# A change to a kernel

A Trainium2 kernel in raw Bass. Each change is traced through the code before it is run; then its result is given, and at the end why.

## The inputs

From the reference program:

~~~python
D_MODEL = 1024
BATCH = 1
SEQ = 256
DEPTH = 2
MEM_LEN = 256
ATTN_HEADS = 8
ATTN_WIDTH = D_MODEL // 2
ATTN_HEAD_DIM = ATTN_WIDTH // ATTN_HEADS
POOL_GROUPS = 4
POOL_WIDTH = D_MODEL // 4
POOL_GROUP_DIM = POOL_WIDTH // POOL_GROUPS
POOL_WINDOWS = (2, 4, 8, 16)
CONV_GROUPS = 4
CONV_WIDTH = D_MODEL // 4
CONV_K = 3
MIX_WIDTH = ATTN_WIDTH + POOL_WIDTH + CONV_WIDTH
IN_SPLIT_WIDTHS = (ATTN_WIDTH, ATTN_WIDTH, ATTN_WIDTH, POOL_WIDTH, CONV_WIDTH, CONV_WIDTH, CONV_WIDTH)
IN_PROJ_WIDTH = sum(IN_SPLIT_WIDTHS)
DILATED_BRANCHES = ((128, 1), (512, 4), (2048, 16))
MAX_WINDOW = 2048
Q_BLOCK = 128
NEG_INF = -1e30
REL_BUCKETS = 32
REL_MAX_DIST = 128
XATTN_HEADS = 4
XATTN_HEAD_DIM = 128
XATTN_WIDTH = XATTN_HEADS * XATTN_HEAD_DIM
D_FF_DENSE = 2816
N_EXPERTS = 8
TOP_K = 2
D_FF_EXPERT = 3584
N_DENSE = (DEPTH + 1) // 2
N_MOE = DEPTH // 2
EPS = 1e-6
kernel_name = "hybrid_dilated_pool_conv_moe_trunk"
_drawn_inputs = setup_inputs
def setup_inputs(seed: int = 0) -> dict:
    key = jax.random.key(seed)
    ks = jax.random.split(key, 24)
    f32 = jnp.float32
    def w(k, shape, fan_in):
        return jax.random.normal(k, shape, f32) * (fan_in ** -0.5)
    def gain(k, shape):
        return 1.0 + 0.02 * jax.random.normal(k, shape, f32)
    return {
        "x": jax.random.normal(ks[0], (BATCH, SEQ, D_MODEL), f32),
        "mem": jax.random.normal(ks[1], (BATCH, MEM_LEN, D_MODEL), f32),
        "rel_bias": 0.5 * jax.random.normal(ks[2], (REL_BUCKETS, ATTN_HEADS), f32),
        "mem_norm_g": gain(ks[3], (D_MODEL,)),
        "mix_norm_g": gain(ks[4], (DEPTH, D_MODEL)),
        "w_in": w(ks[5], (DEPTH, D_MODEL, IN_PROJ_WIDTH), D_MODEL),
        "conv_w": w(ks[6], (DEPTH, CONV_K, CONV_WIDTH), CONV_K),
        "pool_w": w(ks[7], (DEPTH, POOL_GROUPS, POOL_GROUP_DIM, POOL_GROUP_DIM), POOL_GROUP_DIM),
        "pool_scale": gain(ks[8], (DEPTH, POOL_WIDTH)) + 0.1 * jax.random.normal(ks[9], (DEPTH, POOL_WIDTH), f32),
        "w_out": w(ks[10], (DEPTH, MIX_WIDTH, D_MODEL), MIX_WIDTH),
        "xattn_norm_g": gain(ks[11], (DEPTH, D_MODEL)),
        "wq_x": w(ks[12], (DEPTH, D_MODEL, XATTN_WIDTH), D_MODEL),
        "wkv_x": w(ks[13], (DEPTH, D_MODEL, 2 * XATTN_WIDTH), D_MODEL),
        "wo_x": w(ks[14], (DEPTH, XATTN_WIDTH, D_MODEL), XATTN_WIDTH),
        "ffn_norm_g": gain(ks[15], (DEPTH, D_MODEL)),
        "w13_dense": w(ks[16], (N_DENSE, D_MODEL, 2 * D_FF_DENSE), D_MODEL),
        "w2_dense": w(ks[17], (N_DENSE, D_FF_DENSE, D_MODEL), D_FF_DENSE),
        "router_w": w(ks[18], (N_MOE, D_MODEL, N_EXPERTS), D_MODEL),
        "w13_moe": w(ks[19], (N_MOE, N_EXPERTS, D_MODEL, 2 * D_FF_EXPERT), D_MODEL),
        "w2_moe": w(ks[20], (N_MOE, N_EXPERTS, D_FF_EXPERT, D_MODEL), D_FF_EXPERT),
        "final_norm_g": gain(ks[21], (D_MODEL,)),
    }
def setup_inputs(seed=0):
    import zlib
    import numpy as np
    out = dict(_drawn_inputs(seed))
    spreads = {}
    factors = {'mem_norm_g': 4.799, 'xattn_norm_g': 8.0, 'final_norm_g': 7.555, 'ffn_norm_g': 3.043}
    for name, (base, spread) in spreads.items():
        noise = np.random.default_rng([zlib.crc32(name.encode()), seed]).standard_normal(out[name].shape)
        drawn = base * np.exp(spread * noise) if base else spread * noise
        out[name] = __import__('jax').numpy.asarray(drawn.astype(out[name].dtype))
    for name, factor in factors.items():
        out[name] = (out[name] * factor).astype(out[name].dtype)
    return out
~~~

## The kernel

This version passes the check below. Parts that the changes do not touch are left out, as marked.

~~~python
from contextlib import ExitStack
import numpy as np
import concourse.bass as bass
from concourse import mybir
F32, F32R, I32, BF16 = mybir.dt.float32, mybir.dt.float32r, mybir.dt.int32, mybir.dt.bfloat16
ACT = mybir.ActivationFunctionType
ALU = mybir.AluOpType
AX = mybir.AxisListType
P = 128
D = 1024
KD = D // P
T = 256
NT = T // P
DEPTH = 2
EPS = 1e-6
HEADS, DH = 8, 64
PAIRS = HEADS // 2
# ... lines 18 to 20 left out
XHEADS, XDH = 4, 128
XSCALE = XDH ** -0.5
# ... lines 23 to 26 left out
OVER = 6
# ... lines 28 to 111 left out
class Chain:
    def __init__(self, eng, sem):
        self.eng, self.sem, self.n = eng, sem, 0
    def step(self, ins):
        ins.then_inc(self.sem, 1)
        self.n += 1
        return ins
    def wait(self):
        self.eng.wait_ge(self.sem, self.n)
    def link(self, ins):
        self.step(ins)
        self.wait()
# ... lines 124 to 162 left out
def _build(nc, io, ctx):
# ... lines 164 to 170 left out
    def sem(name):
        if name not in sems:
            sems[name] = ctx.enter_context(nc.semaphore(name))
        return sems[name]
# ... lines 175 to 183 left out
    yT_hi = sb("yT_hi", [P, KD, T], F32R)
    yT_lo = sb("yT_lo", [P, KD, T], F32R)
    g_row = sb("g_row", [P, D])
    bias = sb("bias", [P, HEADS, T])
    qk = sb("qk", [P, 2, PAIRS, T])
    v = sb("v", [P, NT, 512])
    probT = sb("probT", [P, 2, 512])
    prob = sb("prob", [P, 2, 512])
    conv_u = sb("conv_u", [P, 2, T + 2])
    pool_u = sb("pool_u", [P, 2, T + 2])
    pool_a = sb("pool_a", [P, 2, T + 16])
    pool_b = sb("pool_b", [P, 2, T + 16])
    pool_inv = sb("pool_inv", [P, 2, T])
# ... lines 197 to 205 left out
    mx = sb("mx", [P, 4, NT])
    nmx = sb("nmx", [P, 4, NT])
    den = sb("den", [P, NT, HEADS])
    rden = sb("rden", [P, NT, HEADS])
# ... lines 210 to 224 left out
    shifted = sb("shifted", [P, 2, NT, OVER])
    offs = sb("offs", [P, OVER])
# ... lines 227 to 229 left out
    S = prob[:, 0, 0:NT * P].rearrange("p (t r) -> p t r", t=NT)
    bank = [ctx.enter_context(nc.psum_tensor(f"bank{i}", [P, 512], F32)) for i in range(8)]
# ... lines 232 to 234 left out
    earlier = pool_u[:, 0, 0:NE * NE].rearrange("p (a b) -> p a b", a=NE)
    over_earlier = pool_b[:, 0, 64:64 + NE * NE].rearrange("p (a b) -> p a b", a=NE)
    number = pool_u[:, 0, 128:128 + OVER * NE].rearrange("p (k e) -> p k e", k=OVER)
    beyond = pool_u[:, 0, 176:176 + OVER * NE].rearrange("p (k e) -> p k e", k=OVER)
# ... lines 239 to 245 left out
    ident = mats[:, 0, :]
    before = counts[:, 0, :]
    ones = counts[:, 1, :]
    spare = probT
    iota = mats[:, 3, :]
    xn_flat = xn[:, :, :].rearrange("p t d -> p (t d)")
    qk_flat = qk[:, :, :, :].rearrange("p a b t -> p (a b t)")
    x_tiles = [x[:, t, :] for t in range(NT)]
    mem_tiles = [qk[:, a, :, :].rearrange("p b t -> p (b t)") for a in range(NT)]
    table = probT[0:BUCKETS + 1, 0, 0:SKEW_W]
    skew_rows = probT[0:HEADS, 1, 0:SKEW_W]
    conv_c = xn_flat[:, 1536:2048].rearrange("p (b t) -> p b t", b=2)
# ... lines 258 to 264 stand in the diff
    slots += [over_at(f"slot_{name}", [P, UNIT], at[name])[:, :] for name in ("bias", "qk", "xT_lo", "memT_lo", "memT_hi")]
    for n in range(SPLIT):
        s = units_from(layer_stream_units(DEPTH)).split(n)
        for name in ("w_hi", "w_lo"):
            slots.append(over_at(f"slot_{name}{s}", [P, UNIT], at[name] + s * UNIT * 4)[:, :])
    slots += [over_at(f"slot_{name}", [P, UNIT], at[name])[:, :] for name in ("yT_hi", "yT_lo", "xT_hi")]
    assert len(slots) == RING
    mid_x = over_at("mid_x", [P, KD, MID], at["v"])
    hT = over_at("hT", [P, 2, 3, P], at["v"] + 3072)
    few_x = over_at("few_x", [P, KD, FEW], at["v"] + 6144)
    places = over_at("places", [P, NT, P], at["prob"] + 1024, BF16)
    hidden = over_at("hidden", [P, 3 * P], at["prob"] + 2048)
    pool_at = (at["conv_u"] + 63) // 64 * 64
    last_y = over_at("last_y", [P, 512], pool_at)
    plain_xT = over_at("plain_xT", [P, KD, T], at["xT_hi"])
    row_gate = offs[:, 0:1]
    y_hi = over_at("y_hi", [P, 6 * P], pool_at, F32R)
    y_lo = over_at("y_lo", [P, 6 * P], pool_at + 3072, F32R)
    spread = over_at("spread", [P, 4, T], pool_at + 6144, F32R)
    assert pool_at + 10240 <= at["pool_inv"] + 2048
    over_y_hi = over_at("over_y_hi", [P, 6 * P], at["yT_hi"], F32R)
# ... lines 286 to 291 stand in the diff
    def used(eng, st, u):
        eng.wait_ge(sem("unit_used"), st.upto(u) + 2 * SPLIT)
    def hold(eng, name, count):
        eng.wait_ge(sem(name), count)
        eng.sem_inc(sem("held"), 1)
    @block.sync
    def _(sp):
        def load(st, u, src, width=UNIT):
            hold(sp, f"free{st.slot(u)}", st.freed(u))
            sp.dma_start(raw[:, st.slot(u), 0:width], src).then_inc(sem(f"raw{st.slot(u)}"), 16)
        for t in range(NT):
            sp.dma_start(x_tiles[t], io["x"][0, t * P:(t + 1) * P, :]).then_inc(sem(f"x_in{t}"), 16)
        sp.dma_start(g_row[:, :], io["mix_norm_g"][0].rearrange("(o d) -> o d", o=1).broadcast_to([P, D]))\
            .then_inc(sem("first_gain_in"), 16)
        sp.dma_start(ident, io["mats"][:, 0, :]).then_inc(sem("ident_in"), 16)
        for l in range(DEPTH):
            st = layer_stream(l)
            for u in range(LAYER_UNITS):
                load(st, u, io["layer_units"][l, u])
                if l == 0 and u == RAW - 1:
                    sp.wait_ge(sem("skew_rows"), 1)
                    sp.dma_start(skew.ap(), skew_rows.unsqueeze(1).broadcast_to([HEADS, SKEW_P, SKEW_W]))\
                        .then_inc(sem("skew_out"), 16)
                    sp.wait_ge(sem("skew_out"), 16)
                    for a in range(0, P, SKEW_P):
                        sp.dma_start(bias[a:a + SKEW_P, :, :],
                                     bass.AP(skew, P - 1 - a, [[SKEW_W - 1, SKEW_P], [SKEW_P * SKEW_W, HEADS], [1, T]]))\
# ... lines 319 to 323 left out
        last = layer_stream(DEPTH - 1)
# ... lines 325 to 327 left out
        room += [("logits", DEPTH * HEADS), ("xlogits_mm", DEPTH * XHEADS), unit_done(17)] + [unit_done(19)] * 2
# ... lines 329 to 345 left out
        with sp.If(n_items > NE):
            with sp.Fori(0, OVER) as k:
# ... lines 348 to 357 left out
        for t in range(NT):
            for half in range(2):
                s = slice(half * 512, (half + 1) * 512)
                sp.wait_ge(sem("xn_ready"), 4 * (3 * DEPTH + 1) + 2 * t + half + 1)
# ... lines 362 to 399 left out
    def _(act):
        def hi(st, u, which=(0, 1), free=None):
            act.wait_ge(sem(f"raw{st.slot(u)}"), st.landed(u))
            n = UNIT // 2
            for half in which:
                act.wait_ge(sem("unit_used"), st.upto(*free) + 2 * SPLIT if free else st.upto(u, half))
                act.activation(w_hi[:, st.split(u), half, :], raw[:, st.slot(u), half * n:(half + 1) * n], ACT.Copy)\
                    .then_inc(sem("unit_hi"), 1)
# ... lines 408 to 420 left out
        def guess(m, t):
# ... lines 422 to 426 left out
            act.activation(r0[:, t:t + 1], lnv[:, t:t + 1], ACT.Exp, scale=-0.5).then_inc(sem("rstd_guess"), 1)
# ... lines 428 to 432 left out
        def plain_turned(m, t, b):
            act.wait_ge(sem("xT_mm"), m * 4 + 2 * t + 1)
            act.activation(plain_xT[:, 0:4, t * P:(t + 1) * P], banks4(b), ACT.Copy).then_inc(sem("lower_xT"), 1)
# ... lines 436 to 447 left out
        def silu_tiles(width, tiles, g_bank, scales=None):
            for t in range(tiles):
                act.activation(hid[:, t, 0:width], bank[g_bank + t][:, 0:width], ACT.Silu,
                               scale=1.0 if scales is None else scales[:, t:t + 1]).then_inc(sem("silu"), 1)
# ... lines 452 to 468 left out
        for l in range(DEPTH):
            l1 = l + 1
# ... lines 471 to 473 left out
            for t in range(NT):
                act.activation(v[:, t, :], bank[t][:, :], ACT.Copy).then_inc(sem("v_sb"), 1)
# ... lines 476 to 487 left out
            for b in range(2):
                act.activation(qk[:, 0, 2 * b:2 * b + 2, :], bank[4 + b][:, :].rearrange("p (c t) -> p c t", c=2),
                               ACT.Copy, scale=DH ** -0.5).then_inc(sem("q_sb"), 1)
            hi(st, 6)
            hi(st, 7)
            def exps(p):
                for h in (2 * p, 2 * p + 1):
                    act.wait_ge(sem("logits"), l * HEADS + h + 1)
                    for t, (a, b) in enumerate(((0, P), (P, 3 * P))):
                        act.activation(probs[h % 4][:, a:b], probs[h % 4][:, a:b], ACT.Exp, bias=nmx[:, h % 4, t:t + 1],
                                       accum_out=den[:, t, h:h + 1]).then_inc(sem("exp"), 1)
            def weigh(p):
                act.wait_ge(sem("rden"), l * PAIRS + p + 1)
                for h in (2 * p, 2 * p + 1):
                    for t, (a, b) in enumerate(((0, P), (P, 3 * P))):
                        act.activation(probs[h % 4][:, a:b], probs[h % 4][:, a:b], ACT.Copy, scale=rden[:, t, h:h + 1])\
                            .then_inc(sem("weighed"), 1)
            def heads_hi(n):
                act.wait_ge(sem("pv_mm"), l * PAIRS + 2 * n + 2)
                act.activation(yT_hi[:, 2 * n:2 * n + 2, :], bank[4 + n][:, :].rearrange("p (k t) -> p k t", k=2), ACT.Copy)\
# ... lines 508 to 513 left out
            act.activation(pool_u[:, :, 2:], bank[2][:, :].rearrange("p (b t) -> p b t", b=2), ACT.Copy)\
                .then_inc(sem("u_sb"), 1)
            act.activation(conv_c, bank[3][:, :].rearrange("p (b t) -> p b t", b=2), ACT.Copy)\
# ... lines 517 to 522 left out
            act.wait_ge(sem("pool_mm"), l1)
            act.wait_ge(sem("params_in"), l * 48 + 64)
            for b in range(2):
                act.activation(yT_hi[:, 4 + b, :], bank[5][:, b * T:(b + 1) * T], ACT.Copy, scale=pool_s[:, b:b + 1])\
# ... lines 527 to 534 left out
            act.wait_ge(sem("conv_y"), l1)
            act.activation(yT_hi[:, 6:8, :], conv_y, ACT.Copy).then_inc(sem("conv_hi"), 1)
# ... lines 537 to 543 left out
            for b in range(2):
                act.activation(qk[:, 1, 2 * b:2 * b + 2, :], bank[6 * b][:, :].rearrange("p (c t) -> p c t", c=2),
                               ACT.Copy).then_inc(sem("xk_sb"), 1)
            hi(st, 18)
            hi(st, 19)
            used(act, st, 17)
            for b in range(2):
                act.activation(qk[:, 0, 2 * b:2 * b + 2, :], bank[1 + 6 * b][:, :].rearrange("p (c t) -> p c t", c=2),
                               ACT.Copy).then_inc(sem("xq_sb"), 1)
            hi(st, 20)
            if l == DEPTH - 1:
                act.wait_ge(sem("mats_in"), 16)
# ... lines 556 to 581 stand in the diff
                squares_of_sum(m, n, 0, 1, spare)
                guess(m, 0)
                squares_of_sum(m, n, 1, 0, spare)
                plain_turned(m, 0, 4)
                squares_of_sum(m, n, 1, 1, spare)
                plain_turned(m, 1, 6)
                guess(m, 1)
                for t in range(NT):
                    act.wait_ge(sem("rms"), NT + t + 1)
                    act.activation(xn[:, t, :], xn[:, t, :], ACT.Copy, scale=rstd[:, t:t + 1]).then_inc(sem("rows_normed"), 1)
# ... lines 592 to 638 left out
        def rows_in(i, many, first_rows=False):
            if many:
                for b in range(2):
# ... lines 642 to 645 left out
                    last = act.activation(mid_x[:, 4 * b:4 * b + 4, :],
                                          bank[6 + b][:, 0:4 * MID].rearrange("p (k r) -> p k r", k=4), ACT.Copy)
                    if b == 1 or first_rows:
                        last.then_inc(sem("rows_in"), 1)
            else:
                act.wait_ge(sem("gather_mm"), i + 2)
                act.activation(few_x[:, :, :], bank[6][:, :].rearrange("p (k r) -> p k r", k=KD), ACT.Copy)\
# ... lines 653 to 675 left out
        for t in range(NT):
            act.activation(top[:, 2, t:t + 1], top[:, 1, t:t + 1], ACT.Exp, scale=rstd[:, t:t + 1]).then_inc(sem("top_exp"), 1)
# ... lines 678 to 689 left out
        act.activation(last_y[:, :], bank[4][:, :], ACT.Copy, scale=row_gate).then_inc(sem("last_y"), 1)
# ... lines 691 to 708 left out
    def _(dve):
        c = Chain(dve, sem("dve_step"))
        def lo(st, u, which=(0, 1)):
            n = UNIT // 2
            for half in which:
                dve.wait_ge(sem("unit_hi"), st.upto(u, half))
                dve.tensor_tensor(w_lo[:, st.split(u), half, :], raw[:, st.slot(u), half * n:(half + 1) * n],
                                  w_hi[:, st.split(u), half, :].bitcast(F32), ALU.subtract)\
                    .then_inc(sem(f"free{st.slot(u)}"), 1)
# ... lines 718 to 722 left out
        def rest(out, src, hi_part):
            return dve.tensor_tensor(out, src, hi_part.bitcast(F32), ALU.subtract)
# ... lines 725 to 728 left out
        def root(m, t, told=False):
# ... lines 730 to 737 left out
            last = dve.tensor_tensor(rstd[:, a], r0[:, a], newton[:, a], ALU.mult)
# ... lines 739 to 742 left out
        def scaled(m, t, src):
            dve.wait_ge(sem("gain_in" if m else "first_gain_in"), 16 * m if m else 16)
            for half in range(2):
                s = slice(half * 512, (half + 1) * 512)
                dve.scalar_tensor_tensor(xn[:, t, s], src[t][:, s], rstd[:, t:t + 1], g_row[:, s],
                                         ALU.mult, ALU.mult).then_inc(sem("xn_ready"), 1)
        def turned_lo(m, t, banks, dst_hi, dst_lo):
            for half in range(2):
                dve.wait_ge(sem("xT_hi"), m * 4 + 2 * t + half + 1)
                s = (slice(None), slice(4 * half, 4 * half + 4), slice(t * P, (t + 1) * P))
                rest(dst_lo[s], banks4(banks[half]), dst_hi[s]).then_inc(sem("xT_lo"), 1)
        def plain_turned(m, t, b):
            dve.wait_ge(sem("xT_mm"), m * 4 + 2 * t + 2)
            dve.tensor_copy(plain_xT[:, 4:8, t * P:(t + 1) * P], banks4(b)).then_inc(sem("upper_xT"), 1)
# ... lines 757 to 781 left out
        def gate_tiles(width, tiles, silus, u_bank=0):
            for t in range(tiles):
                dve.wait_ge(sem("silu"), silus + (t + 1))
                dve.scalar_tensor_tensor(hid[:, t, 0:width], bank[u_bank + t][:, 0:width], rstd[:, t:t + 1],
                                         hid[:, t, 0:width], ALU.mult, ALU.mult).then_inc(sem("hid_ready"), 1)
        def hidT_lo(width, tiles, g_bank, his):
            n = width // P
            for t in range(tiles):
                dve.wait_ge(sem("hidT_hi"), his + (t + 1))
                s = (slice(None), slice(0, n), slice(t * P, (t + 1) * P))
                rest(yT_lo[s], banks4(g_bank + t)[:, 0:n, :], yT_hi[s]).then_inc(sem("hidT_lo"), 1)
# ... lines 793 to 807 left out
        st = layer_stream(0)
# ... lines 809 to 815 left out
        for l in range(DEPTH):
            l1 = l + 1
# ... lines 818 to 841 left out
            def maxima(p):
                for h in (2 * p, 2 * p + 1):
# ... lines 844 to 851 left out
                    dve.tensor_scalar(nmx[:, h % 4, :], mx[:, h % 4, :], -1.0, None, ALU.mult)\
                        .then_inc(sem("logits"), 1)
            def weights(p):
                dve.wait_ge(sem("exp"), l * (2 * HEADS) + 4 * (p + 1))
                dve.reciprocal(rden[:, :, 2 * p:2 * p + 2], den[:, :, 2 * p:2 * p + 2]).then_inc(sem("rden"), 1)
# ... lines 857 to 862 left out
            def heads_lo(n):
                dve.wait_ge(sem("attn_hi"), l * 2 + n + 1)
                rest(yT_lo[:, 2 * n:2 * n + 2, :], bank[4 + n][:, :].rearrange("p (k t) -> p k t", k=2),
                     yT_hi[:, 2 * n:2 * n + 2, :]).then_inc(sem("attn_lo"), 1)
            maxima(0)
            lo(st, 8, which=(0,))
            maxima(1)
            weights(0)
            lo(st, 8, which=(1,))
            lo(st, 9)
            dve.wait_ge(sem("u_sb"), l1)
            c.link(dve.tensor_tensor(B, U, pool_u[:, :, 1:T + 1], ALU.add))
            c.step(dve.tensor_tensor(A[64:128, 0, :], B[64:128, 0, :], back(pool_b, 2)[64:128, 0, :], ALU.add))
            c.link(dve.tensor_tensor(A[:, 1, :], B[:, 1, :], back(pool_b, 2)[:, 1, :], ALU.add))
            c.link(dve.tensor_tensor(B[:, 1, :], A[:, 1, :], back(pool_a, 4)[:, 1, :], ALU.add))
# ... lines 878 to 880 left out
            c.link(dve.tensor_tensor(A[64:128, 1, :], B[64:128, 1, :], back(pool_b, 8)[64:128, 1, :], ALU.add))
            dve.wait_ge(sem("params_in"), l * 48 + 64)
            c.step(dve.tensor_tensor(pooled[0:64], B[0:64], pool_inv[0:64, :, :], ALU.mult))
            c.link(dve.tensor_tensor(pooled[64:128], A[64:128], pool_inv[64:128, :, :], ALU.mult))
            dve.tensor_tensor(pooled, pooled, U, ALU.subtract).then_inc(sem("pooled"), 1)
            lo(st, 10, which=(0,))
# ... lines 887 to 889 left out
            lo(st, 10, which=(1,))
            turned_pair(2)
            dve.wait_ge(sem("pool_hi"), l1 * 2)
            for b in range(2):
                dve.scalar_tensor_tensor(yT_lo[:, 4 + b, :], bank[5][:, b * T:(b + 1) * T], pool_s[:, b:b + 1],
                                         yT_hi[:, 4 + b, :].bitcast(F32), ALU.mult, ALU.subtract)\
                    .then_inc(sem("pool_lo"), 1)
            weights(3)
            lo(st, 11, which=(0,))
            dve.wait_ge(sem("c_sb"), l1)
            used(dve, st, 9)
            now_u, h_bank, b_bank = conv_u[:, :, 2:], bank[2], bank[3]
            c.link(dve.tensor_tensor(now_u, conv_c, h_bank[:, :].rearrange("p (b t) -> p b t", b=2), ALU.mult))
            for b in range(2):
                c.step(dve.tensor_scalar(conv_y[:, b, :], now_u[:, b, :], conv_w[:, 0, b:b + 1], None, ALU.mult))
            c.wait()
            turned_pair(3)
            for tap in (1, 2):
                for b in range(2):
                    c.step(dve.scalar_tensor_tensor(conv_y[:, b, :], conv_u[:, b, 2 - tap:2 - tap + T],
                                                    conv_w[:, tap, b:b + 1], conv_y[:, b, :], ALU.mult, ALU.add))
                c.wait()
            dve.tensor_tensor(conv_y, conv_y, b_bank[:, :].rearrange("p (b t) -> p b t", b=2), ALU.mult)\
                .then_inc(sem("conv_y"), 1)
            heads_lo(0)
            dve.wait_ge(sem("conv_hi"), l1)
            dve.wait_ge(sem("conv_y"), l1)
            rest(yT_lo[:, 6:8, :], conv_y, yT_hi[:, 6:8, :]).then_inc(sem("conv_lo"), 1)
            lo(st, 11, which=(1,))
            heads_lo(1)
            lo(st, 12)
            lo(st, 13)
            lo(st, 14)
            norm_of_sum(3 * l + 2, 7 * l, (6, 7, 0, 1), (2, 3, 4, 5), (12, 13), 15, st)
            for u in range(17, 20):
# ... lines 925 to 955 stand in the diff
                                  gain_cols[:, :].unsqueeze(2).broadcast_to([P, KD, NE]),
# ... lines 957 to 979 stand in the diff
                s = slice(half * 512, (half + 1) * 512)
                dve.tensor_tensor(xn[:, t, s], x[:, t, s], g_row[:, s], ALU.mult).then_inc(sem("xn_ready"), 1)
            if l == DEPTH - 1:
                m = 3 * l + 3
                dve.wait_ge(sem("gain_in"), 16 * m)
                for half in range(2):
                    dve.wait_ge(sem("sum_mm"), 7 * l + 3 + half)
                    add_part(0, half, half)
                    dve.wait_ge(sem("x_part"), 4 * (3 * l + 1) + half + 1)
# ... lines 989 to 1003 left out
            else:
# ... lines 1005 to 1012 left out
                lo(st, 23, which=(0,))
# ... lines 1014 to 1022 left out
                lo(st, 23, which=(1,))
# ... lines 1024 to 1027 left out
                lo(st, 24)
            if l < 1:
                st = units_from(LAYER_UNITS)
                lo(st, 3)
                lo(st, 4)
                lo(st, 5, which=(0,))
                dve.wait_ge(sem("rms"), NT)
                gate_tiles(FT, NT, 0, 4)
                lo(st, 5, which=(1,))
                for j in range(1, DENSE_STEPS):
                    e = 6 * j - 2
                    hidT_lo(FT, NT, 2, (j - 1) * NT)
                    for u in range(e + 2, e + 6):
                        lo(st, u)
                    gate_tiles(FT, NT, j * NT)
                    lo(st, e + 6)
                    if j < DENSE_STEPS - 1:
                        lo(st, e + 7)
                e = 6 * DENSE_STEPS - 2
                hidT_lo(FT, NT, 2, (DENSE_STEPS - 1) * NT)
                lo(st, e + 1)
                lo(st, e + 2)
                gate_tiles(FT // 2, NT, DENSE_STEPS * NT)
                lo(st, e + 3)
                hidT_lo(FT // 2, NT, 2, DENSE_STEPS * NT)
                lo(st, e + 4)
# ... lines 1054 to 1187 left out
        def last_scaled(m, t):
            dve.wait_ge(sem("gain_in"), 16 * m)
            for half in range(2):
                s = slice(half * 512, (half + 1) * 512)
                dve.scalar_tensor_tensor(xn[:, t, s], bank[last_banks[2 * t + half]][:, :], rstd[:, t:t + 1], g_row[:, s],
                                         ALU.mult, ALU.mult).then_inc(sem("xn_ready"), 1)
        def add_back(i, col, which):
            for n in which:
# ... lines 1196 to 1198 left out
                dve.scalar_tensor_tensor(x[:, t, s], bank[6 + half][:, :], gate[:, t, col:col + 1], x[:, t, s],
                                         ALU.mult, ALU.add).then_inc(sem("added"), 1)
# ... lines 1201 to 1239 left out
        with dve.If(n_items > NE):
            with dve.Fori(0, OVER) as k:
                with dve.If(n_items > k + NE):
# ... lines 1243 to 1251 left out
                    for n, per_item in enumerate((pos, gate)):
                        dve.tensor_copy(shifted[:, n, :, 0:OVER - 1], per_item[:, :, NE + 1:ITEMS]).then_inc(sem("shift"), 1)
                    dve.wait_ge(sem("shift"), k * 4 + 2)
                    for n, per_item in enumerate((pos, gate)):
                        dve.tensor_copy(per_item[:, :, NE:ITEMS - 1], shifted[:, n, :, 0:OVER - 1]).then_inc(sem("shift"), 1)
# ... lines 1257 to 1268 left out
    def _(pe):
# ... lines 1270 to 1273 left out
        def halves(st, u, which=(0, 1)):
# ... lines 1275 to 1277 left out
        def tokens_out(st, u, kn, width, xs, banks, first, last, which=(0, 1), tiles=None, count=True):
            x_hi, x_lo, k_x = xs
            n = kn // 2
            for half, h, lo_ in halves(st, u, which):
                for t in range(len(banks)) if tiles is None else tiles:
                    for k in range(n):
                        s, r = slice(k * width, (k + 1) * width), slice(t * P, (t + 1) * P)
                        kx = k_x + half * n + k
                        mm = passes(bank[banks[t]][:, 0:width], x_hi[:, kx, r], x_lo[:, kx, r], h[:, s], lo_[:, s],
                                    first and half == 0 and k == 0, last and half == 1 and k == n - 1)
                if count:
                    mm.then_inc(sem("unit_used"), 1)
            return mm
        def features_out(st, u, k0, xs, banks, first, last, which=(0, 1)):
# ... lines 1292 to 1309 left out
        def turn_plain(t, half, b):
            pe.wait_ge(sem("x_part"), 4 * (3 * DEPTH - 2) + 2 * t + half + 1)
# ... lines 1312 to 1356 left out
        for l in range(DEPTH):
            l1 = l + 1
# ... lines 1359 to 1374 left out
            pe.wait_ge(sem("q_sb"), l1 * 2)
            pe.wait_ge(sem("k_sb"), l1 * 2)
            def logits(p):
                if p:
                    pe.wait_ge(sem("logits"), l * HEADS + 2 * p)
                for out, queries, keys in ((slice(0, P), slice(0, P), slice(0, P)), (slice(P, 3 * P), slice(P, T), slice(0, T))):
                    for a in range(2):
                        r = slice(a * 64, a * 64 + 64)
                        mm = pe.matmul(bank[6 + a][:, out], qk[r, 0, p, queries], qk[r, 1, p, keys], start=True, stop=True)
                        if out.start:
                            mm.then_inc(sem("logits_mm"), 1)
            def turn_pair(p):
                if p == 0:
                    pe.wait_ge(sem("v_sb"), l1 * 2)
                else:
                    pe.wait_ge(sem("probT_sb"), l * HEADS + 2 * p)
                for h in (2 * p, 2 * p + 1):
                    pe.wait_ge(sem("weighed"), l * (2 * HEADS) + 2 * h + 2)
                    for b in range(3):
                        mm = pe.transpose(bank[h % 2][:, b * P:(b + 1) * P], probs[h % 4][:, b * P:(b + 1) * P], ident)
                    mm.then_inc(sem("probT_mm"), 1)
            def values(p):
                pe.wait_ge(sem("probT_sb"), l * HEADS + 2 * p + 2)
                if p == 2:
                    pe.wait_ge(sem("pool_lo"), l1 * 2)
                c0 = (p % 2) * T
                for b, out, moving in ((0, slice(c0, c0 + T), slice(0, 2 * P)), (1, slice(c0 + P, c0 + T), slice(2 * P, 3 * P))):
                    for a in range(2):
                        d = slice((2 * p + a) * DH, (2 * p + a + 1) * DH)
                        mm = pe.matmul(bank[4 + p // 2][a * DH:(a + 1) * DH, out], v[:, b, d], probT[:, a, moving],
                                       start=(b == 0), stop=(b == 1), skip_group_check=True)
# ... lines 1406 to 1415 left out
            pe.wait_ge(sem("u_sb"), l1)
            pe.wait_ge(sem("c_sb"), l1)
# ... lines 1418 to 1422 left out
            hold(pe, "pooled", l1)
            for b in range(2):
                for g in range(2):
                    r = slice(g * 64, g * 64 + 64)
                    mm = pe.matmul(bank[5][r, b * T:(b + 1) * T], pool_w[r, b, :], pooled[r, b, :], start=True, stop=True)
# ... lines 1428 to 1435 left out
            pe.wait_ge(sem("logits"), l1 * HEADS)
            pe.wait_ge(sem("pool_lo"), l1 * 2)
            tokens_out(st, 10, 4, 512, (yT_hi, yT_lo, 4), (6, 7), True, False, which=(0,))
            values(3)
            tokens_out(st, 11, 4, 512, (yT_hi, yT_lo, 4), (0, 1), True, False, which=(0,))
            pe.wait_ge(sem("conv_lo"), l1)
            tokens_out(st, 10, 4, 512, (yT_hi, yT_lo, 4), (6, 7), False, False, which=(1,))
            tokens_out(st, 11, 4, 512, (yT_hi, yT_lo, 4), (0, 1), False, False, which=(1,))
            pe.wait_ge(sem("attn_lo"), l1 * NT)
            m = 3 * l + 2
            project(st, 12, m, (yT_hi, yT_lo, 0), (6, 7, 0, 1), (2, 3, 4, 5))
            ms = (memT_hi, memT_lo)
            features_out(st, 14, 0, ms, (0, 6), True, False)
            turn_tile(m, 1, (4, 5))
            features_out(st, 15, 4, ms, (0, 6), False, True)
            turned(m, 1, 1)
            features_out(st, 16, 0, xs, (1, 7), True, False)
            features_out(st, 17, 4, xs, (1, 7), False, True)
            ms_lower, ms_upper = (memT_hi, memT_lo, 0), (memT_hi, memT_lo, 4)
# ... lines 1455 to 1509 stand in the diff
            pe.wait_ge(sem("xyT_lo"), l * 4 + 4)
            tokens_out(st, 20, 4, 512, ys, (0, 2), True, True, tiles=(1,))
            tokens_out(st, 21, 4, 512, ys, (1, 3), True, True, which=(0,), tiles=(1,))
            if l == DEPTH - 1:
                turn_plain(0, 0, 4)
                turn_plain(0, 1, 5)
            else:
                turn_tile(m, 0, (4, 5))
            tokens_out(st, 21, 4, 512, ys, (1, 3), True, True, which=(1,), tiles=(1,))
            def up(st, u, between, width, xs, banks):
                for m in range(2):
                    if m == 1 and between is not None:
                        between()
                    tokens_out(st, u + m, 4, width, (xs[0], xs[1], 4 * m), banks, m == 0, m == 1)
            def turn(width, tiles):
                for t in range(tiles):
                    for k in range(width // P):
                        mm = pe.transpose(bank[2 + t][:, k * P:(k + 1) * P], hid[:, t, k * P:(k + 1) * P], ident)
                mm.then_inc(sem("hidT_mm"), 1)
            def down(st, u, m, first=False, tiles=(0, 1), count=True):
                for half, h, lo_ in halves(st, u):
                    k = 2 * m + half
                    for t in tiles:
                        r = slice(t * P, (t + 1) * P)
                        for col in range(2):
                            s = slice(col * 512, (col + 1) * 512)
                            mm = passes(bank[4 + 2 * col + t][:, :], yT_hi[:, k, r], yT_lo[:, k, r], h[:, s], lo_[:, s],
                                        first and k == 0, False)
                    if count:
                        mm.then_inc(sem("unit_used"), 1)
            def down_short(st, u, t, col):
                s, r = slice(col * 512, (col + 1) * 512), slice(t * P, (t + 1) * P)
                for half, h, lo_ in halves(st, u):
                    mm = passes(bank[4 + 2 * col + t][:, :], yT_hi[:, half, r], yT_lo[:, half, r], h[:, s], lo_[:, s],
# ... lines 1544 to 1548 left out
            if l < 1:
# ... lines 1550 to 1566 left out
                tokens_out(st, e, KD, FT // 2, (xT_hi, xT_lo, 0), (0, 1), True, False, which=(0,))
                turn(FT, NT)
                tokens_out(st, e, KD, FT // 2, (xT_hi, xT_lo, 0), (0, 1), False, True, which=(1,))
                pe.wait_ge(sem("hidT_lo"), DENSE_STEPS * NT)
                tokens_out(st, e + 1, KD, FT // 2, (xT_hi, xT_lo, 0), (2, 3), True, True)
# ... lines 1572 to 1574 left out
                down(st, e + 3, 1, tiles=(0,), count=False)
# ... lines 1576 to 1578 left out
                down(st, e + 3, 1, tiles=(1,))
# ... lines 1580 to 1593 left out
        def idle_turns(n, shared):
            for _ in range(n):
                for q in range(4):
# ... lines 1597 to 1599 left out
                    elif q < 3:
                        pe.matmul(bank[2][r, 0:384], x[:, 1, r], x[:, 1, 0:384], start=True, stop=True,
                                  skip_group_check=True)
# ... lines 1603 to 1632 left out
        def lay_x():
            for n, b in enumerate(last_banks):
                t, half = n // 2, n % 2
                pe.matmul(bank[b][:, :], ident, x[:, t, half * 512:(half + 1) * 512], start=True, stop=False,
                          skip_group_check=True)
# ... lines 1638 to 1783 left out
        for n, b in enumerate(last_banks):
            t, half = n // 2, n % 2
            r = slice(half * FEW, (half + 1) * FEW)
            pe.matmul(bank[b][:, :], spread[r, half, t * P:(t + 1) * P].bitcast(F32), last_y[r, :], start=False, stop=True,
                      skip_group_check=True).then_inc(sem("last_out_mm"), 1)
# ... lines 1789 to 1809 left out
~~~

## The check

Each version is built for the chip and then run in the instruction-level simulator with its race detector on. The run must end, and the outputs must be finite and agree with the reference within bounds. A version can fail by a data race, a semaphore race, a deadlock, NaN or inf, wrong values, a read of memory that it has not written, or a refusal by the build. The simulator fills memory that was never written with NaN and refuses most reads of bytes that still belong to an earlier tile. The race detector takes semaphore waits and drains, with what follows from them, as order. Queue order serves between TensorE's matmuls and transposes, except in the row-tile case below; on another engine it does not order a compute instruction's write after an earlier compute instruction's read, whatever the distance. It also counts as data races, when nothing orders them, two engines on one PSUM bank and 32-partition quadrant, reads included; two matmuls from different row tiles of one tiling mode into one bank and quadrant; and two Pool instructions in which different Q7 cores both read or both write the same 16 partitions, the cores being counted from each operand's start partition. A wait on an engine's compute instruction covers its earlier compute instructions. Most reads of SBUF or PSUM bytes last written under another tensor's name are refused, padding included.

## Change 1, to the kernel above

~~~diff
--- before.py
+++ after.py
@@ -258,7 +258,6 @@
     conv_y = pool_a[:, :, 16:]
     xprobT = [probT[:, h, :].rearrange("p (t m) -> p t m", t=NT) for h in range(2)] + [pool_a[:, :, 16:], pool_b[:, :, 16:]]
     pooled = xn_flat[:, 1024:1536].rearrange("p (b t) -> p b t", b=2)
-    y_tok = xn_flat[:, 0:1024].rearrange("p (t f) -> p t f", t=NT)
     probs = [prob[:, 0, :], prob[:, 1, :], xn_flat[:, 0:512], xn_flat[:, 512:1024]]
     hid = qk_flat[:, 0:1024].rearrange("p (t f) -> p t f", t=NT)
     slots = [raw[:, (MOE_BASE + n) % RAW, :] for n in range(RAW)]
@@ -286,6 +285,9 @@
     over_y_lo = over_at("over_y_lo", [P, 6 * P], at["yT_lo"], F32R)
     over_spread = over_at("over_spread", [P, 4, T], at["xT_hi"], F32R)
     last_banks = (6, 7, 1, 5)
+    xlogit_banks = (2, 3, 6, 7)
+    def heads_of_pair(b, t):
+        return bank[b][:, :].rearrange("p (h t) -> p h t", h=2)[:, :, t * P:(t + 1) * P]
     def banks4(b):
         return bank[b][:, :].rearrange("p (k t) -> p k t", t=P)
     block = ctx.enter_context(nc.Block())
@@ -556,26 +558,25 @@
                 act.activation(counts[:, :, :], mats[:, 1:3, :], ACT.Copy).then_inc(sem("counts"), 1)
             for h in range(XHEADS):
                 act.wait_ge(sem("xmax"), l * XHEADS + h + 1)
-                if h >= 2:
-                    act.wait_ge(sem("xprobT_mm"), l * XHEADS + h - 1)
                 for t in range(NT):
-                    act.activation(prob[:, h % 2, t * T:(t + 1) * T], bank[2 + h % 2][:, t * T:(t + 1) * T], ACT.Exp,
-                                   scale=XSCALE, bias=nmx[:, h % 2, t:t + 1],
+                    act.activation(probs[h][:, t * T:(t + 1) * T], bank[xlogit_banks[h]][:, t * T:(t + 1) * T], ACT.Exp,
+                                   scale=XSCALE, bias=nmx[:, h, t:t + 1],
                                    accum_out=den[:, t, h:h + 1]).then_inc(sem("xexp"), 1)
-                if h == 1:
-                    hi(st, 21)
+            hi(st, 21)
             act.wait_ge(sem("xv_mm"), l1)
             act.activation(v[:, 0, :], bank[4][:, :], ACT.Copy).then_inc(sem("xv_sb"), 1)
             used(act, st, 19)
             act.activation(v[:, 1, :], bank[5][:, :], ACT.Copy).then_inc(sem("xv_sb"), 1)
+            for t in range(NT):
+                for pair in range(2):
+                    if t == 0:
+                        act.wait_ge(sem("xpv_mm"), l * XHEADS + 2 * pair + 2)
+                    else:
+                        act.wait_ge(sem("xyT_lo"), l * 4 + pair + 1)
+                    act.activation(yT_hi[:, 2 * pair:2 * pair + 2, t * P:(t + 1) * P], heads_of_pair(6 + pair, t), ACT.Copy)\
+                        .then_inc(sem("xyT_hi"), 1)
             if l < 1:
                 hi(st, 22)
-            for pair in range(2):
-                act.wait_ge(sem("xyT_mm"), l * 2 + pair + 1)
-                k = slice(2 * pair, 2 * pair + 2)
-                for t in range(NT):
-                    act.activation(yT_hi[:, k, t * P:(t + 1) * P], banks4(4 + 2 * pair + t)[:, k, :], ACT.Copy)\
-                        .then_inc(sem("xyT_hi"), 1)
             if l == DEPTH - 1:
                 m, n = 3 * l + 3, 3 * l + 1
                 squares_of_sum(m, n, 0, 0, spare)
@@ -925,31 +926,33 @@
                 lo(st, u)
             def xmax(h):
                 dve.wait_ge(sem("xlogits_mm"), l * XHEADS + h + 1)
-                if h >= 2:
-                    dve.wait_ge(sem("xexp"), (l * XHEADS + h - 1) * NT)
-                c.link(dve.tensor_reduce(mx[:, h % 2, :], bank[2 + h % 2][:, :].rearrange("p (t m) -> p t m", t=NT),
+                c.link(dve.tensor_reduce(mx[:, h, :], bank[xlogit_banks[h]][:, :].rearrange("p (t m) -> p t m", t=NT),
                                          AX.X, ALU.max))
-                dve.tensor_scalar(nmx[:, h % 2, :], mx[:, h % 2, :], -XSCALE, None, ALU.mult)\
-                    .then_inc(sem("xmax"), 1)
+                dve.tensor_scalar(nmx[:, h, :], mx[:, h, :], -XSCALE, None, ALU.mult).then_inc(sem("xmax"), 1)
+            def xweigh(h):
+                dve.wait_ge(sem("xexp"), (l * XHEADS + h + 1) * NT)
+                c.link(dve.reciprocal(rden[:, :, h:h + 1], den[:, :, h:h + 1]))
+                for t in range(NT):
+                    dve.tensor_scalar(probs[h][:, t * T:(t + 1) * T], probs[h][:, t * T:(t + 1) * T], rden[:, t, h:h + 1], None,
+                                      ALU.mult).then_inc(sem("xweighed"), 1)
             def turned_probs(h):
                 dve.wait_ge(sem("xprobT_mm"), l * XHEADS + h + 1)
                 dve.tensor_copy(xprobT[h], bank[h % 2][:, :].rearrange("p (t m) -> p t m", t=NT)).then_inc(sem("xprobT_sb"), 1)
-            def over_sums(pair):
-                dve.wait_ge(sem("xpv_mm"), l * XHEADS + 2 * pair + 2)
-                for t in range(NT):
-                    d = slice(2 * pair * XDH, (2 * pair + 2) * XDH)
-                    dve.tensor_tensor(y_tok[:, t, d].rearrange("p (h d) -> p h d", h=2),
-                                      bank[(6, 2)[pair] + t][:, d].rearrange("p (h d) -> p h d", h=2),
-                                      rden[:, t, 2 * pair:2 * pair + 2].unsqueeze(2).broadcast_to([P, 2, XDH]), ALU.mult)\
-                        .then_inc(sem("xy_tok"), 1)
             def turned_heads(pair, t):
-                dve.wait_ge(sem("xyT_hi"), l * 4 + 2 * pair + t + 1)
-                k = slice(2 * pair, 2 * pair + 2)
-                s = (slice(None), k, slice(t * P, (t + 1) * P))
-                rest(yT_lo[s], banks4(4 + 2 * pair + t)[:, k, :], yT_hi[s]).then_inc(sem("xyT_lo"), 1)
-            xmax(0)
-            xmax(1)
-            lo(st, 20)
+                dve.wait_ge(sem("xyT_hi"), l * 4 + 2 * t + pair + 1)
+                s = (slice(None), slice(2 * pair, 2 * pair + 2), slice(t * P, (t + 1) * P))
+                rest(yT_lo[s], heads_of_pair(6 + pair, t), yT_hi[s]).then_inc(sem("xyT_lo"), 1)
+            for h in range(XHEADS):
+                xmax(h)
+            xweigh(0)
+            xweigh(1)
+            lo(st, 20, which=(0,))
+            xweigh(2)
+            xweigh(3)
+            lo(st, 20, which=(1,))
+            turned_probs(0)
+            turned_probs(1)
+            lo(st, 21, which=(0,))
             if l == DEPTH - 1:
                 dve.wait_ge(sem("router_in"), 64)
                 dve.tensor_tensor(router_wide[:, 0:KD * NE].rearrange("p (k e) -> p k e", k=KD), router[:, :, :],
@@ -957,23 +960,16 @@
                                   ALU.mult).then_inc(sem("router_gain"), 1)
                 c.step(dve.tensor_tensor(earlier, less8[:, 0, :].unsqueeze(1).broadcast_to([P, NE, NE]),
                                          less8[:, 0, :].unsqueeze(2).broadcast_to([P, NE, NE]), ALU.is_lt))
+            turned_probs(2)
+            turned_probs(3)
+            turned_heads(0, 0)
+            turned_heads(1, 0)
+            turned_heads(0, 1)
+            turned_heads(1, 1)
+            lo(st, 21, which=(1,))
+            if l == DEPTH - 1:
                 for k in range(OVER):
                     c.step(dve.memset(number[:, k, :], float(k)))
-            turned_probs(0)
-            turned_probs(1)
-            xmax(2)
-            xmax(3)
-            lo(st, 21)
-            dve.wait_ge(sem("xexp"), l1 * (NT * XHEADS))
-            c.link(dve.reciprocal(rden[:, :, 0:XHEADS], den[:, :, 0:XHEADS]))
-            turned_probs(2)
-            turned_probs(3)
-            over_sums(0)
-            turned_heads(0, 0)
-            over_sums(1)
-            turned_heads(0, 1)
-            turned_heads(1, 0)
-            turned_heads(1, 1)
             if l < 1:
                 lo(st, 22)
             def times_gain(t, half):
@@ -1455,55 +1451,42 @@
             tokens_out(st, 18, 4, 512, ms_lower, (4, 5), True, False, which=(0,))
             def xlogits(h):
                 for t in range(NT):
-                    mm = pe.matmul(bank[2 + h % 2][:, t * T:(t + 1) * T], qk[:, 0, h, t * P:(t + 1) * P],
+                    mm = pe.matmul(bank[xlogit_banks[h]][:, t * T:(t + 1) * T], qk[:, 0, h, t * P:(t + 1) * P],
                                    qk[:, 1, h, :], start=True, stop=True)
                 mm.then_inc(sem("xlogits_mm"), 1)
             def turn_probs(h):
-                pe.wait_ge(sem("xexp"), (l * XHEADS + h + 1) * 2)
+                pe.wait_ge(sem("xweighed"), (l * XHEADS + h + 1) * NT)
                 if h >= 2:
                     pe.wait_ge(sem("xprobT_sb"), l * XHEADS + h - 1)
                 for b in range(4):
-                    mm = pe.transpose(bank[h % 2][:, b * P:(b + 1) * P], prob[:, h % 2, b * P:(b + 1) * P], ident)
+                    mm = pe.transpose(bank[h % 2][:, b * P:(b + 1) * P], probs[h][:, b * P:(b + 1) * P], ident)
                 mm.then_inc(sem("xprobT_mm"), 1)
             def xpv(h):
                 pe.wait_ge(sem("xprobT_sb"), l * XHEADS + h + 1)
-                d = slice(h * XDH, (h + 1) * XDH)
-                for t in range(NT):
-                    for b in range(2):
-                        mm = pe.matmul(bank[(6, 2)[h // 2] + t][:, d], xprobT[h][:, t, b * P:(b + 1) * P], v[:, b, d],
-                                       start=(b == 0), stop=(b == 1))
+                for b in range(2):
+                    mm = pe.matmul(bank[6 + h // 2][:, (h % 2) * T:(h % 2) * T + T], v[:, b, h * XDH:(h + 1) * XDH],
+                                   xprobT[h][:, :, b * P:(b + 1) * P], start=(b == 0), stop=(b == 1), skip_group_check=True)
                 mm.then_inc(sem("xpv_mm"), 1)
-            def turn_heads(pair):
-                for t in range(NT):
-                    pe.wait_ge(sem("xy_tok"), l * 4 + 2 * pair + t + 1)
-                    for k in range(2 * pair, 2 * pair + 2):
-                        mm = pe.transpose(bank[4 + 2 * pair + t][:, k * P:(k + 1) * P], y_tok[:, t, k * P:(k + 1) * P], ident)
-                mm.then_inc(sem("xyT_mm"), 1)
             pe.wait_ge(sem("xk_sb"), l1 * 2)
             pe.wait_ge(sem("xq_sb"), l1 * 2)
-            xlogits(0)
-            xlogits(1)
+            for h in range(XHEADS):
+                xlogits(h)
             tokens_out(st, 18, 4, 512, ms_lower, (4, 5), True, False, which=(1,))
+            tokens_out(st, 19, 4, 512, ms_upper, (4, 5), False, True, tiles=(0,), count=False).then_inc(sem("xv_mm"), 1)
             turn_probs(0)
             turn_probs(1)
-            xlogits(2)
-            xlogits(3)
-            tokens_out(st, 19, 4, 512, ms_upper, (4, 5), False, True, tiles=(0,), count=False).then_inc(sem("xv_mm"), 1)
             tokens_out(st, 19, 4, 512, ms_upper, (4, 5), False, True, tiles=(1,))
             turn_probs(2)
             turn_probs(3)
             pe.wait_ge(sem("xv_sb"), l1 * 2)
-            xpv(0)
-            xpv(1)
-            xpv(2)
-            turn_heads(0)
-            xpv(3)
+            pe.wait_ge(sem("xexp"), l1 * (NT * XHEADS))
+            for h in range(XHEADS):
+                xpv(h)
             m, ys = 3 * l + 3, (yT_hi, yT_lo, 0)
             pe.wait_ge(sem("xyT_lo"), l * 4 + 1)
             tokens_out(st, 20, 4, 512, ys, (0, 2), True, True, which=(0,), tiles=(0,), count=False)
-            turn_heads(1)
             tokens_out(st, 21, 4, 512, ys, (1, 3), True, True, which=(0,), tiles=(0,), count=False)
-            pe.wait_ge(sem("xyT_lo"), l * 4 + 3)
+            pe.wait_ge(sem("xyT_lo"), l * 4 + 2)
             for col in range(2):
                 tokens_out(st, 20 + col, 4, 512, ys, (col, 2 + col), True, True, which=(1,), tiles=(0,), count=False)\
                     .then_inc(sem("sum_mm"), 1)
~~~

### Trace

1. Diff in order:
- `y_tok` is dropped; `xlogit_banks = (2, 3, 6, 7)` and `heads_of_pair` (half-bank columns) are added.
- ACT: exps go to `probs[h]` with `nmx[:, h]`; `hi(st, 21)` follows all four; `yT_hi` is copied straight from banks 6 and 7; `hi(st, 22)` comes later.
- DVE: `xmax` takes four banks, `xweigh` scales probabilities in place, `over_sums` goes, `turned_heads` reads banks 6 and 7. `lo` 20/21 are halved and moved, as is the `number` memset.
- PE: four logits up front, unit 19 tile 0 earlier, turns wait `xweighed`, `xpv` has V stationary, `turn_heads` is gone, and an `xyT_lo` wait falls from +3 to +2.

2. Are banks 6 and 7 free for `xlogits(2)` and `(3)`? They held half of K and Q: `features_out(st, 14, 0, ms, (0, 6)...)` and `(1, 7)`. ACT evacuates them under `xk_sb` and `xq_sb`. PE waits for both at `l1 * 2` before the first logit. Banks 2 and 3 are entered at the same point as before. Units 18 and 19 write only banks 4 and 5. No conflict at entry.

3. Who else touches a logit bank? DVE reduces bank `xlogit_banks[h]`, links, then increments `xmax` on the negation. ACT waits `xmax >= 4l+h+1` before reading that bank, so the two readers never meet in it. The removed `h >= 2` waits guarded shared `prob` halves (ACT's, on `xprobT_mm`) and shared banks, `mx` and `nmx` (DVE's, on `xexp`); each head now owns a buffer in `probs`, a bank and a column (`mx`, `nmx` have four). Reusing those columns next layer follows `xexp`, on which DVE waits. That removal is covered.

4. `probs[2]` and `probs[3]` are `xn_flat[:, 0:1024]`, the first token tile. Could the norm still be reading it? PE turned that tile before the Q product, and logits come after that product. ACT writes `probs[2]` only after `xmax`, which follows `xlogits_mm`; a wait on a TensorE instruction covers its earlier ones. Afterwards `times_gain` writes `xn` on DVE. It comes after `turned_probs(3)`, which waited `xprobT_mm = 4l+4`, hence after PE's last read. ACT's writes are ordered through `xexp`. Closed in both directions.

5. Weights: `xweigh(h)` waits `xexp >= (4l+h+1)*2`. For l=0, h=0 that is 2; h=3 is 8; l=1, h=3 is 16. ACT increments twice per head. The reciprocal is linked before `rden` is read, which the Trainium skill requires on VectorE (a DRAIN does not make a same-engine read safe). Each head increments `xweighed` twice, matching PE's `(4l+h+1)*NT`. The `[P,1]` scalar and SBUF in/out are legal. Each `rden` column is the right query row for tile t.

6. Layout of `xpv`. Transposed block 2t+b holds keys of tile b by queries of tile t. `xprobT[h][:, :, b*P:(b+1)*P]` picks [128 keys, 2, 128 queries], 256 moving columns. `v[:, b, h*128:...]` is keys by head features. The output is [d, 256 tokens] in bank 6+h//2, columns (h%2)*256. `heads_of_pair(6+pair, t)` takes [P, 2, 128], matching `yT_hi[:, 2*pair:2*pair+2, t*P:...]`. Values come out normalised and transposed, as the removed path gave them. The moving operand has a strided three-level pattern and a flat output of equal size, 256; all operands start at partition 0. Whether the builder objects to unequal ranks is not shown in the printed lines.

7. Does sharing a bank destroy a head? The skill's PSUM page says a first matmul clears the bits of the whole bank and quadrants, not the data. Head 0 completes b=0 and b=1 before head 1 starts; head 1's clear leaves head 0's columns intact. Heads 2 and 3 likewise in bank 7.

8. PE overwrites logits in banks 6 and 7 with `xpv`. It waits `xexp >= l1*8`, so all ACT reads are over, and each follows its DVE reduction. Readers next: ACT waits `xpv_mm` 4l+2 for bank 6, when PE may write only bank 7, then 4l+4 for bank 7.

9. ACT against DVE on banks 6 and 7. ACT order (t,pair): 00, 01, 10, 11, counts 1 to 4. DVE order (pair,t): (0,0) waits 1, (1,0) waits 2, (0,1) waits 3, (1,1) waits 4. ACT's third copy re-reads bank 6 after `xyT_lo >= 4l+1`; the fourth re-reads bank 7 after 4l+2. While DVE reads bank 6 for (0,0), ACT may read bank 7 only; while DVE does (1,0) on 7, ACT reads 6. DVE's (0,1) on 6 can meet ACT's fourth on 7. Distinct banks throughout.

10. Output projection. Units 20 and 21, half 0, tile 0 need k=0,1: count 4l+1, the (0,0) write. Half 1 needs k=2,3, tile 0: now the second increment, so +2 is right. Tile 1 waits 4l+4. Bank 0 and 1 copies are complete since `xpv(2)` and `xpv(3)` waited `xprobT_sb`; banks 2 and 3 are covered by `xexp`. Turns into banks 4 and 5 follow `xv_sb`. Later use of banks 6 and 7 follows 4l+4.

11. Deadlock? PE issues all logits, the rest of 18 and tile 0 of 19 without needing an exp. Turn 0 and 1 need `xweigh(0)`, `(1)`, which need only exps. Tile 1 of 19 then counts. `hi(st, 21)` sits after the exps; even if it needed unit 19 used, that is reached. Turn 2 and 3 need `turned_probs(0)`, `(1)`, behind `lo(st, 20)`, whose `hi` precedes the exps. `lo(st, 21, which=(1,))` follows `turned_heads(1, 1)`, which needs ACT and `xpv` only. `hi(st, 22)` now follows all `yT_hi` copies, so PE's `xyT_lo` waits are not held by it. The `router_in` wait comes after half of `lo` 21 instead of before; more raw halves are freed, not fewer. No cycle.

12. `turned_probs` writes `probT`, `pool_a`, `pool_b`. The `number` memset lies in `pool_u` columns 128 to 175, apart from all of them. `spare` is `probT`; ACT's `squares_of_sum` comes after `xpv_mm` 4l+4, when PE has read it. `number`'s reader is left out; steps of `c` are cumulative, so a later chain wait covers them.

13. Does any left-out line still use `y_tok`, `xy_tok` or `xyT_mm`? The printed `room` entries use `logits`, `xlogits_mm` and unit counts only. `xlogits_mm` at 8 still marks the last read of `qk`.

14. The riskiest access is the double reading of banks 6 and 7 by ACT and DVE; `act.wait_ge(sem("xyT_lo"), l * 4 + pair + 1)` closes it. What remains is the rank of the matmul operand. The forecast is a pass.

Verdict before the run: it passes the check (chance of passing: 86 in 100).

### Result

The version passed the check. It also gave the right result on a Trainium2 chip.

## Why change 1 passed

A near version failed with a data race:

~~~text
PsumBankConflict: PSUM bank conflict (core 0): DVE READ(bank6) and the earlier Activation READ(bank6) both use PSUM bank 6, partitions 0-31, and nothing orders them: the earlier instruction is Activation instruction #139 and engine DVE is only synchronized with Activation instructions through #138.
Prior Instruction I-3937 : ACT Activation out=[dt.float32r@yT_hi_set+128:[[2048, 128], [256, 2], [1, 128]]] in=[dt.float32@bank6_set+128:[[512, 128], [256, 2], [1, 128]], 0, 1, 0] func=ActivationFunctionType.Copy  update:S[xyT_hi]++1
[cut]
~~~

From that version to this one:

~~~diff
--- before.py
+++ after.py
@@ -568,9 +568,11 @@
             used(act, st, 19)
             act.activation(v[:, 1, :], bank[5][:, :], ACT.Copy).then_inc(sem("xv_sb"), 1)
-            for pair in range(2):
-                act.wait_ge(sem("xpv_mm"), l * XHEADS + 2 * pair + 2)
-                k = slice(2 * pair, 2 * pair + 2)
-                for t in range(NT):
-                    act.activation(yT_hi[:, k, t * P:(t + 1) * P], heads_of_pair(6 + pair, t), ACT.Copy)\
+            for t in range(NT):
+                for pair in range(2):
+                    if t == 0:
+                        act.wait_ge(sem("xpv_mm"), l * XHEADS + 2 * pair + 2)
+                    else:
+                        act.wait_ge(sem("xyT_lo"), l * 4 + pair + 1)
+                    act.activation(yT_hi[:, 2 * pair:2 * pair + 2, t * P:(t + 1) * P], heads_of_pair(6 + pair, t), ACT.Copy)\
                         .then_inc(sem("xyT_hi"), 1)
             if l < 1:
@@ -938,5 +940,5 @@
                 dve.tensor_copy(xprobT[h], bank[h % 2][:, :].rearrange("p (t m) -> p t m", t=NT)).then_inc(sem("xprobT_sb"), 1)
             def turned_heads(pair, t):
-                dve.wait_ge(sem("xyT_hi"), l * 4 + 2 * pair + t + 1)
+                dve.wait_ge(sem("xyT_hi"), l * 4 + 2 * t + pair + 1)
                 s = (slice(None), slice(2 * pair, 2 * pair + 2), slice(t * P, (t + 1) * P))
                 rest(yT_lo[s], heads_of_pair(6 + pair, t), yT_hi[s]).then_inc(sem("xyT_lo"), 1)
@@ -962,6 +964,6 @@
             turned_probs(3)
             turned_heads(0, 0)
+            turned_heads(1, 0)
             turned_heads(0, 1)
-            turned_heads(1, 0)
             turned_heads(1, 1)
             lo(st, 21, which=(1,))
@@ -1485,5 +1487,5 @@
             tokens_out(st, 20, 4, 512, ys, (0, 2), True, True, which=(0,), tiles=(0,), count=False)
             tokens_out(st, 21, 4, 512, ys, (1, 3), True, True, which=(0,), tiles=(0,), count=False)
-            pe.wait_ge(sem("xyT_lo"), l * 4 + 3)
+            pe.wait_ge(sem("xyT_lo"), l * 4 + 2)
             for col in range(2):
                 tokens_out(st, 20 + col, 4, 512, ys, (col, 2 + col), True, True, which=(1,), tiles=(0,), count=False)\
~~~

The easiest place to break was banks 6 and 7, which ACT copies into `yT_hi` and DVE reads again for `yT_lo`. The check counts two engines on one bank and quadrant as a race, reads included. The PSUM page says such a pair also raises a collision on trn2.

In the near version ACT ran both tiles of a pair back to back, with only an `xpv_mm` wait before them. DVE's first `turned_heads` waited for `xyT_hi` at `l * 4 + 1`, which covered only the t=0 copy. The message names an ACT read of bank 6 at offset +128, the t=1 half. It is instruction #139, while DVE was synchronized only through #138. The DVE instruction is cut from the message; it is likely `turned_heads(0, 0)`.

Here ACT alternates banks 6, 7, 6, 7 and waits `act.wait_ge(sem("xyT_lo"), l * 4 + pair + 1)` before returning to each. DVE takes the same order with `l * 4 + 2 * t + pair + 1`, so its second read of a bank also follows ACT's second copy. The waits form no cycle: ACT's third copy needs DVE's first read, which needs only ACT's first copy. With (1, 0) now second, PE's `l * 4 + 2` covers both pairs of tile 0.

The trace in hindsight. The forecast was right. Step 9 decided it: it ran the ACT and DVE orders side by side and found distinct banks wherever the two engines can overlap. Step 10 recounted PE's changed wait correctly. Step 9 did not spell out that the mutual waits between ACT and DVE cannot lock, and step 11 did not name them; the counts above show it. The result settles the doubt left in steps 6 and 14, since the build accepted the three-level moving operand with a flat output. Step 4's claim that PE had already turned the first tile before the Q product, step 11's allowance for what `hi(st, 21)` waits on, and step 12's reader of `number` rested partly on left-out lines.

To carry over. When a change lets two engines read the same PSUM bank in turn, check each engine's return to the bank for a wait on the other's last read, even when the two reads touch different columns. When the order of increments changes, recount every wait on that semaphore.
